# A change to a kernel

A Trainium2 kernel in raw Bass. Each change is traced through the code before it is run; then its result is given, and at the end why.

## The inputs

From the reference program:

~~~python
D_MODEL = 1024
BATCH = 1
SEQ = 256
DEPTH = 2
MEM_LEN = 256
BRANCH_W = D_MODEL
NH_M = 4
DV_M = BRANCH_W // NH_M
DQK_M = DV_M // 2
MLSTM_CHUNK = 64
CONV_K = 4
SGU_GROUPS = 4
SGU_CHUNK = 128
D_SGU = BRANCH_W
NH_X = 4
DH_X = BRANCH_W // NH_X
N_BRANCH = 3
DFF = 256 * ((8 * D_MODEL // 3 + 255) // 256)
N_NORMS = 7
EPS = 1e-6
NEG_INIT = -1e30
W_IN_SIZES = (2 * NH_M * DQK_M, NH_M * DV_M, NH_M * DV_M, NH_M, NH_M, D_SGU, D_SGU, NH_X * DH_X, N_BRANCH * BRANCH_W)
W_IN_COLS = sum(W_IN_SIZES)
GRID_W = 64
CTX_LEN = 256
NORM_EPS = 1e-6
FFN_DIM = 4 * D_MODEL
HEAD_DIM = 64
RWKV_DIM = D_MODEL // 2
RWKV_HEADS = RWKV_DIM // HEAD_DIM
DECAY_LORA = 64
AAA_LORA = 64
GATE_LORA = 128
RWKV_COLS = 3 * RWKV_DIM + DECAY_LORA + AAA_LORA + GATE_LORA
RWKV_GN_EPS = 64e-5
DIFF_V = 2 * HEAD_DIM
DIFF_HEADS = (D_MODEL // 2) // DIFF_V
DIFF_QK = DIFF_HEADS * 2 * HEAD_DIM
DIFF_COLS = 2 * DIFF_QK + DIFF_HEADS * DIFF_V
HYB_IN = RWKV_COLS + DIFF_COLS
Q_BLOCK = 128
def setup_inputs(seed=0):
    out = dict(first_inputs(seed))
    for name, value in second_inputs(seed + 1).items():
        if name != "x":
            out[name + "_2"] = value
    return out
def setup_inputs(seed=0):
    import zlib
    import numpy as np
    out = dict(_drawn_inputs(seed))
    spreads = {}
    factors = {'b_i': 8.0, 'norm_f_g_2': 3.006}
    for name, (base, spread) in spreads.items():
        noise = np.random.default_rng([zlib.crc32(name.encode()), seed]).standard_normal(out[name].shape)
        drawn = base * np.exp(spread * noise) if base else spread * noise
        out[name] = jnp.asarray(drawn.astype(out[name].dtype))
    for name, factor in factors.items():
        out[name] = (out[name] * factor).astype(out[name].dtype)
    return out
~~~

## The kernel

This version passes the check below. Parts that the changes do not touch are left out, as marked.

~~~python
import itertools
import math
from contextlib import ExitStack
import concourse.bass as bass
import numpy as np
from concourse import mybir
F32 = mybir.dt.float32
F32R = mybir.dt.float32r
ALU = mybir.AluOpType
ACT = mybir.ActivationFunctionType
AX = mybir.AxisListType.X
P = 128
# ... lines 13 to 28 left out
        self.block, self.nc = c.block, c.nc
        self.steps_done = c.ctx.enter_context(c.nc.semaphore(name))
# ... lines 31 to 33 left out
class Core:
    def __init__(self, nc, block, ctx):
        self.nc, self.block, self.ctx = nc, block, ctx
        self.steps_done = ctx.enter_context(nc.semaphore("steps_done"))
# ... lines 38 to 64 left out
        self.ps = ctx.enter_context(nc.psum_tensor("banks", [P, 8, BANK], F32))
# ... lines 66 to 128 left out
        at = self.steps
# ... lines 130 to 159 left out
    def split_input(self, x, hi, lo):
        at, made = self.steps, self.inputs_split
        pieces = [slice(k, k + KD // 4) for k in range(0, KD, KD // 4)]
        @self.block.scalar
        def _(s):
            s.wait_ge(self.steps_done, at)
            for piece in pieces:
                s.activation(hi[:, piece, :], x[:, piece, :], ACT.Copy).then_inc(self.input_hi_made, 1)
# ... lines 168 to 194 left out
    def hi_unit(self, s, u, chunk, unit, x=None):
        s.wait_ge(self.raw_arrived[u], chunk * 16 + 16)
        s.wait_ge(self.multiplied, unit + u + 1)
        last = s.activation(self.w_hi[:, u % 2, :], self.raw[:, u, :], ACT.Copy)
        if x is not None:
            last = s.activation(self.stage_hi(u, x), x, ACT.Copy)
# ... lines 201 to 203 left out
        last = v.tensor_tensor(self.w_lo[:, u % 2, :], self.raw[:, u, :], self.w_hi[:, u % 2, :].bitcast(F32),
                               ALU.subtract)
# ... lines 206 to 212 left out
    def split_unit(self, source, shape, x=None):
# ... lines 214 to 220 left out
        def _(s):
# ... lines 222 to 224 left out
            last = s.activation(hi, raw, ACT.Copy)
            if x is not None:
                last = s.activation(self.staged[:, n % RING, 0:1, :], x, ACT.Copy)
# ... lines 228 to 245 left out
    def gemm(self, count, source, shape, product, take_scalar, take_vector, after_scalar=False,
             finish=None, more=False, hold=None, tiles_made=None):
        nc, at, g0 = self.nc, self.steps, self.taken
        ahead, left, h0 = self.units_ahead, self.left_to_empty, self.next_half
        c0, m0 = self.chunks, self.chunks * UNITS
        pairs = (count - 1) // 2 if count >= 5 and not finish else 0
# ... lines 252 to 279 left out
        def _(pe):
# ... lines 281 to 291 left out
            if pairs:
                with pe.Fori(0, pairs) as i:
                    multiply(i * 2 + 1, 1)
                    multiply(i * 2 + 2, 0)
            for chunk in range(1 + 2 * pairs, count):
                multiply(chunk, chunk % 2)
        @self.block.scalar
        def _(s):
# ... lines 300 to 309 left out
            if pairs:
                with s.Fori(0, pairs) as i:
                    split_and_empty(i * 2 + 1, 1)
                    split_and_empty(i * 2 + 2, 0)
            for chunk in range(1 + 2 * pairs, count):
# ... lines 315 to 318 left out
        def _(v):
# ... lines 320 to 331 left out
            if pairs:
                with v.Fori(0, pairs) as i:
                    split_and_empty(i * 2 + 1, 1)
                    split_and_empty(i * 2 + 2, 0)
            for chunk in range(1 + 2 * pairs, count):
# ... lines 337 to 365 left out
    def gemm_token_major(self, tiles, count, source, width, take_scalar, take_vector, after_scalar=False,
                         more=False, hold=None, tiles_made=None):
# ... lines 368 to 392 left out
        nc, at = self.nc, self.steps
# ... lines 394 to 478 left out
    def take_rows(self, out, tiles):
        ps = self.ps
        @self.block.scalar
        def _(s):
            s.wait_ge(self.steps_done, self.steps)
            for t in range(tiles):
                last = s.activation(out[:, t, 0:BANK], ps[:, 2 * t, :], ACT.Copy)
# ... lines 486 to 493 left out
    def transposes(self, quads):
        ident, ps = self.ident, self.ps
        batches = [quads[n:n + 4] for n in range(0, len(quads), 4)]
        def banks_of(n, which):
            for b, (srcs, dst) in enumerate(batches[n]):
                if b % 2 == which:
                    m = srcs[0].shape[-1]
                    yield ps[0:m, n % 2 * 4 + b, 0:len(srcs) * P].rearrange("p (j t) -> p j t", t=P), dst
        for n in range(len(batches) + 1):
# ... lines 503 to 513 left out
            if n:
                @self.block.scalar
                def _(s):
                    s.wait_ge(self.steps_done, at)
                    for src, dst in banks_of(n - 1, 0):
                        last = s.activation(dst, src, ACT.Copy)
# ... lines 520 to 532 left out
    def input_from(self, x, hi, lo, tiles):
        self.split_first_weights()
        at, t0, made, ident = self.steps, self.inputs_transposed, self.inputs_split, self.ident
# ... lines 536 to 548 left out
        def _(s):
            s.wait_ge(self.steps_done, at)
            for n, (t, k) in enumerate(quads):
                s.wait_ge(self.input_transposed, t0 + n + 1)
                s.activation(place(hi, t, k), bank(n), ACT.Copy).then_inc(self.input_hi_made, 1)
# ... lines 554 to 684 left out
    c.after = c.sb("mask_row_after_column", [P, NT, SEQ])
# ... lines 686 to 724 left out
def copy_halves(c, dst):
    def scalar(i, half, s):
        last = None
        for n in dst.scalar:
            last = s.activation(dst.place(i, n), dst.bank(half * 4 + n), ACT.Copy)
        return last
    def vector(i, half, v):
        last = None
# ... lines 733 to 737 left out
    def __init__(self, c, place, banks, width=BANK):
# ... lines 739 to 741 left out
        self.bank = lambda b: c.ps[:, b, 0:width]
def token_copies(c, dst, tiles, width=BANK):
# ... lines 744 to 747 left out
        self.behind, self.parts, self.part = behind, parts, 0
# ... lines 749 to 752 left out
        self.emitted, self.numbers, self.banks = False, {}, None
class Stream:
# ... lines 755 to 813 left out
    def take(self, stretch):
        c, part = self.c, stretch.part
# ... lines 816 to 828 left out
        def _(v):
# ... lines 830 to 832 left out
            which = (part,) if stretch.parts > 1 else ()
            last = stretch.take_vector(v, stretch.banks, *which) if stretch.take_vector else None
# ... lines 835 to 902 left out
        for half in range(2) if u < full else (u % 2,):
# ... lines 904 to 960 left out
    for t, ch in enumerate(c.tile):
# ... lines 962 to 970 left out
    for t, ch in enumerate(c.tile):
# ... lines 972 to 980 left out
    for t, ch in enumerate(c.tile):
# ... lines 982 to 990 left out
    for t, ch in enumerate(c.tile):
        feature_major(c, ch, c.y[:, t, :], x, t, 2 * t)
    stream.split_ahead(3)
def feature_major(c, ch, y, x, t, banks):
# ... lines 995 to 999 left out
    for q in range(2):
# ... lines 1001 to 1010 left out
        def _(s):
            s.wait_ge(ch.turned, ch.turns + q + 1)
            s.activation(place(hi, q), bank(q), ACT.Copy).then_inc(ch.hi_made, 1)
# ... lines 1014 to 1068 left out
    ch = c.side
# ... lines 1070 to 1109 left out
    ch = c.side
# ... lines 1111 to 1133 left out
def mlstm(c, qk_t, v_tok, og, gates, lf, out, temps, stretches):
    heads, dv = 4, 256
    scale = float(P) ** -0.5
    ch, ps, sm = c.side, c.ps, c.small
# ... lines 1138 to 1157 left out
    def bank(first, h, cut=SEQ):
# ... lines 1159 to 1184 left out
    for t in range(NT):
# ... lines 1186 to 1232 left out
        def _(s):
            s.wait_ge(ch.steps_done, ch.steps)
            s.activation(s_t[:, 0:2, 0:n], four(4, n)[:, 0:2, :], ACT.Copy).then_inc(ch.steps_done, 1)
# ... lines 1236 to 1263 left out
        yield from group_norms(ch, [bank(6, h) for h in range(heads)], [y[:, h, :] for h in range(heads)], stats, mv,
                               rs, d2)
# ... lines 1266 to 1321 left out
    ch, ps, sm = c.side, c.ps, c.small
# ... lines 1323 to 1367 left out
def memory_attention(c, q_t, k_t, v_tok, out, p, p_t, stretch):
    heads, dh = 4, 256
    scale = float(dh) ** -0.5
    ch, ps = c.side, c.ps
# ... lines 1372 to 1376 left out
    for t in range(NT):
# ... lines 1378 to 1425 left out
        def _(s):
            s.wait_ge(ch.steps_done, ch.steps)
            s.activation(p_t[:, 0:2, :], four(6)[:, 0:2, :], ACT.Copy).then_inc(ch.steps_done, 1)
# ... lines 1429 to 1460 left out
def first_block(c, a):
# ... lines 1462 to 1505 left out
        ch, m = c.side, c.mod_pieces
        u, area = m % UNITS, m // UNITS - c.mod_groups
        slot = cols(z, c.mods_at[m], 2, BANK)
        bank, columns = 6 + area // 2, slice(area % 2 * SEQ, (area % 2 + 1) * SEQ)
# ... lines 1510 to 1522 left out
    def modulation_sums():
        ch, first, pieces = c.side, c.mod_groups, c.mod_pieces
# ... lines 1525 to 1529 left out
        def _(s):
            s.wait_ge(c.mods_multiplied, pieces)
            s.wait_ge(ch.steps_done, ch.steps)
            for i in range(count):
                last = s.activation(mod_rows[:, i, :], c.ps[:, 6 + i // 2, i % 2 * SEQ:(i % 2 + 1) * SEQ], ACT.Copy)
# ... lines 1535 to 1591 left out
        ch = c.side
# ... lines 1593 to 1613 left out
        ch = c.side
# ... lines 1615 to 1624 left out
    def feed_forward_streams(layer, which):
        w_gu, w_down = a["w_ffn_gu"][layer, which], a["w_ffn_down"][layer, which]
# ... lines 1627 to 1657 left out
        ch = c.side
# ... lines 1659 to 1703 left out
        ch = c.side
# ... lines 1705 to 1781 left out
    def mixing_stretches(layer, st, side):
# ... lines 1783 to 1788 left out
        def features_by(dst):
            def scalar(s, banks):
                return s.activation(dst, bank_features(c, banks), ACT.Copy)
# ... lines 1792 to 1796 left out
        def eight(s, banks):
            return s.activation(if_rows, c.ps[0:8, banks, 0:SEQ], ACT.Copy)
# ... lines 1799 to 1807 left out
        out += [rows_of(D, i, v_tok, ACT.Copy) for i in range(2)]
# ... lines 1809 to 1818 left out
        out += [Stretch(token_units(w_mkv, D + i * BANK), from_memory[1],
                        rows_by(v_mem[:, :, i * BANK:(i + 1) * BANK], ACT.Copy)) for i in range(2)]
        st["kv"] = out[-1]
        def gate(which, i):
            at = (2 * which + i) % 4
            def scalar(s, banks):
                if which == 2:
                    s.wait_ge(c.taken_by_vector, st[f"merge 0 {i}"].taken)
                return s.activation(gates[:, at, :, :], c.ps[:, banks:banks + 2, :], ACT.Sigmoid)
            return Stretch(token_units(w_in, 6 * D + 8 + which * D + i * BANK), token, scalar)
        def merge(which, i):
            gate = gates[:, (2 * which + i) % 4, :, :]
            total = merged[:, :, i * BANK:(i + 1) * BANK]
            def vector(v, banks):
                if which == 0:
# ... lines 1834 to 1838 left out
            def ready():
                name = ("y_m", "y_s", "y_x")[which]
# ... lines 1841 to 1845 left out
            return Stretch(token_units(w_branch[which], i * BANK), tokens_times(c, (more_in, more_in, x_in)[which]),
                           None, vector, ready=ready if i == 0 else None)
        out += [gate(which, i) for which in range(2) for i in range(2)]
        for which in range(3):
            if which == 1:
                out += [gate(2, i) for i in range(2)]
                st["gates"] = out[-1]
            out += [merge(which, i) for i in range(2)]
            for i in range(2):
                st[f"merge {which} {i}"] = out[i - 2]
            st[f"merge {which}"] = out[-1]
# ... lines 1857 to 1923 left out
        last = layer == DEPTH - 1
        columns = itertools.chain(modulation_sums(), modulation_groups(3, 0 if last else MOD_SLOTS + 3))
# ... lines 1926 to 1938 left out
HEADS, HD = 8, 64
# ... lines 1940 to 1962 left out
def shape_constants():
# ... lines 1964 to 1974 left out
    blockwise = np.concatenate([np.stack(merges, 1)[0:P // 2, :, 0:P // 2]] * 2, 0)
    tok = np.arange(SEQ)
    inv = np.float32(10000.0) ** (-np.arange(0, 32, 2, dtype=np.float32) / np.float32(32))
    row = (tok // 64).astype(np.float32)[:, None] * inv
    col = (tok % 64).astype(np.float32)[:, None] * inv
# ... lines 1980 to 1982 left out
    return {
        "pick": ((j % STRIP == t[:, 0:4] % 2) & (j // STRIP % 2 == t[:, 0:4] // 2)).reshape(P, 2, 2).astype(np.float32),
        "shifts": np.stack([shift, from_next, from_before], 1).astype(np.float32),
        "sums": np.stack([sum_forward, sum_backward, strictly_before, halves], 1).astype(np.float32),
        "blockwise": blockwise.astype(np.float32),
# ... lines 1988 to 2011 left out
def modulated_input(c, layer, which, tiles, y, hi, lo, stream=None):
    chains, ps = c.rows_chains[:tiles], c.ps
    ss = cols(c.small, 0, ROWS)
    xs = [(c.h, c.hc)[t // NT][:, t % NT, :] for t in range(tiles)]
    shift, scale = (c.mods[:, layer, (3 * which + n) * KD:(3 * which + n + 1) * KD, :] for n in range(2))
# ... lines 2017 to 2062 left out
    def parts(t, ch):
        tokens = slice(t * P, (t + 1) * P)
        @ch.block.scalar
        def _(s):
            s.wait_ge(ch.steps_done, ch.steps)
            s.activation(hi[:, :, tokens], features(t), ACT.Copy).then_inc(ch.steps_done, 1)
# ... lines 2069 to 2096 left out
class Gate:
# ... lines 2098 to 2108 left out
    def spread(self, banks, free):
# ... lines 2110 to 2122 left out
        def _(s):
            for seq in range(self.seqs):
                s.wait_ge(c.gates_multiplied, multiplied + seq + 1)
                s.activation(two_halves(self.dst[:, seq, :]), c.ps[:, banks + 2 * seq:banks + 2 * seq + 2, :],
                             ACT.Copy).then_inc(c.gates_spread, 1)
# ... lines 2128 to 2134 left out
    for t, ch in enumerate(c.rows_chains[:tiles]):
# ... lines 2136 to 2154 left out
class Mixing:
    def __init__(self, c, a):
# ... lines 2157 to 2162 left out
        self.blockwise = cols(c.arena, CONTEXT, 9, HD)
# ... lines 2164 to 2166 left out
        self.sums = c.future[:, :, :].rearrange("p a (b t) -> p (a b) t", t=P)
# ... lines 2168 to 2181 left out
        c.load(self.blockwise, a["blockwise"])
        c.load(self.sums, a["sums"])
# ... lines 2184 to 2193 left out
def mixed_tokens(c, m, ch, attended):
    ps, rows, quarter = c.ps, m.rows, Q_AT // 4
# ... lines 2196 to 2229 left out
        two = slice(seq * NT, (seq + 1) * NT)
# ... lines 2231 to 2256 left out
        for bank, src in ((0, low), (1, gd)):
# ... lines 2258 to 2268 left out
    def _(s):
        s.wait_ge(ch.steps_done, ch.steps)
        s.activation(m.low_t.rearrange("p a t -> p (a t)"), ps[:, 0, :], ACT.Copy).then_inc(ch.steps_done, 1)
# ... lines 2272 to 2304 left out
    def _(s):
# ... lines 2306 to 2308 left out
        s.activation(gates, ps[:, 0:4, :], ACT.Copy).then_inc(ch.steps_done, 1)
# ... lines 2310 to 2312 left out
def differential_attention(c, m, n, ch, attended):
    scale = HD ** -0.5
    ps, small, x_t = c.ps, c.small, cols_of(c.x_t)
    first_bank = 4 + 2 * n
# ... lines 2317 to 2322 left out
    at = 128 + 8 * n
# ... lines 2324 to 2358 left out
    def turned(srcs, dst):
        @ch.block.tensor
        def _(pe):
            pe.wait_ge(ch.steps_done, ch.steps)
            for t, src in enumerate(srcs):
                for i in range(4):
                    last = pe.transpose(ps[:, first_bank + t, i * P:(i + 1) * P], src[:, i * P:(i + 1) * P],
# ... lines 2366 to 2370 left out
        def _(s):
            s.wait_ge(ch.steps_done, ch.steps)
            s.activation(dst[:, :, 0:P], ps[:, first_bank, :].rearrange("p (i t) -> p i t", t=P),
                         ACT.Copy).then_inc(ch.steps_done, 1)
        @ch.block.vector
        def _(v):
            v.wait_ge(ch.steps_done, ch.steps)
            v.tensor_copy(dst[:, :, P:2 * P],
                          ps[:, first_bank + 1, :].rearrange("p (i t) -> p i t", t=P)).then_inc(ch.steps_done, 1)
# ... lines 2380 to 2383 left out
    for t in range(NT):
# ... lines 2385 to 2388 left out
        def _(s):
            s.wait_ge(ch.steps_done, ch.steps)
            s.activation(sw[:, :, 0, :], x[:, :, 1, :], ACT.Copy)
            s.activation(sw[:, :, 1, :], x[:, :, 0, :], ACT.Copy).then_inc(ch.steps_done, 1)
# ... lines 2393 to 2419 left out
    for tile in range(ROWS):
        for h in (2 * n, 2 * n + 1):
# ... lines 2422 to 2425 left out
            banks = ps[:, first_bank:first_bank + 2, 0:width]
            out = q[:, tile, h * P:(h + 1) * P]
            @ch.block.tensor
            def _(pe):
                pe.wait_ge(ch.steps_done, ch.steps)
                for i, (left, right) in enumerate(((qr_t, kr_t), (qp_t, kc_t)) if main else ((qc_t, kc_t),)):
                    for b in range(2):
                        half = slice(b * HD, (b + 1) * HD)
                        last = pe.matmul(ps[:, first_bank + b, i * SEQ:(i + 1) * SEQ], left[half, h, tokens],
# ... lines 2435 to 2480 left out
            def _(pe):
                pe.wait_ge(ch.steps_done, ch.steps)
                for j in range(keys):
                    last = pe.transpose(ps[:, first_bank, j * P:(j + 1) * P], p_all[:, 0, j * P:(j + 1) * P],
# ... lines 2485 to 2489 left out
            def _(s):
                s.wait_ge(ch.steps_done, ch.steps)
                s.activation(p_t[:, 0:keys, :], ps[:, first_bank, 0:width].rearrange("p (j t) -> p j t", t=P),
                             ACT.Copy).then_inc(ch.steps_done, 1)
# ... lines 2494 to 2496 left out
            def _(pe):
                pe.wait_ge(ch.steps_done, ch.steps)
                for j in range(keys):
                    last = pe.matmul(ps[:, first_bank + 1, 0:P], p_t[:, j, :],
# ... lines 2501 to 2505 left out
            def _(v):
                v.wait_ge(ch.steps_done, ch.steps)
                v.tensor_scalar(out, ps[:, first_bank + 1, 0:P], ratio[:, 0:1], None,
# ... lines 2509 to 2571 left out
def delta_rule_output(c, m, tile, ch, bonus, gain, shift, params, ready):
# ... lines 2573 to 2575 left out
    mine = bonus[:, 0, tile, :]
# ... lines 2577 to 2580 left out
    def _(v):
# ... lines 2582 to 2586 left out
        v.tensor_tensor(mine, mine, bonus[:, 1, tile, :], ALU.add).then_inc(ch.steps_done, 1)
# ... lines 2588 to 2590 left out
    def _(v):
        v.wait_ge(ch.steps_done, ch.steps)
        v.tensor_scalar(mean, mean, 1.0 / HD, None, ALU.mult)
        v.tensor_scalar(mine, mine, 0.5, None, ALU.mult).then_inc(ch.steps_done, 1)
# ... lines 2595 to 2621 left out
    def _(s):
        s.wait_ge(ch.steps_done, ch.steps)
        s.activation(ss, ss, ACT.Sqrt).then_inc(ch.steps_done, 1)
    @ch.block.vector
    def _(v):
        v.wait_ge(ch.steps_done, ch.steps)
        v.tensor_tensor(heads_of(square), heads_of(v_tok), over_width(mine), ALU.mult).then_inc(ch.steps_done, 1)
    ch.steps += 2
    yield
    @ch.block.vector
    def _(v):
        v.wait_ge(ch.steps_done, ch.steps)
        v.reciprocal(ss, ss)
        v.tensor_tensor(square, square, shift, ALU.add).then_inc(ch.steps_done, 1)
    ch.steps += 1
    yield
    @ch.block.vector
    def _(v):
        v.wait_ge(ch.steps_done, ch.steps)
        v.tensor_tensor(y_h, y_h, over_width(ss), ALU.mult).then_inc(ch.steps_done, 1)
    ch.steps += 1
    yield
    @ch.block.vector
    def _(v):
        v.wait_ge(ch.steps_done, ch.steps)
        v.tensor_tensor(y, y, gain, ALU.mult).then_inc(ch.steps_done, 1)
    ch.steps += 1
    yield
    @ch.block.vector
    def _(v):
        v.wait_ge(ch.steps_done, ch.steps)
        v.tensor_tensor(y, y, square, ALU.add).then_inc(ch.steps_done, 1)
    ch.steps += 1
    yield
    @ch.block.vector
    def _(v):
        v.wait_ge(ch.steps_done, ch.steps)
        v.tensor_tensor(y, y, g, ALU.mult).then_inc(ch.steps_done, 1)
    ch.steps += 1
    yield
def hybrid_mixer(c, a, out):
    m = Mixing(c, a)
    rows, ps, small, w = m.rows, c.ps, c.small, c.work
    c.gemm_token_major(range(ROWS), 6, column_chunks(a["hy_w_in_2"][0], 0), BANK,
                       *token_copies(c, rows, range(ROWS)), more=True, tiles_made=c.tiles_made)
    n = HYB - 6 * BANK
    c.gemm_token_major(range(ROWS), 1, column_chunks(a["hy_w_in_2"][0], 6 * BANK, n), n,
                       *token_copies(c, rows[:, :, 6 * BANK:], range(ROWS), n))
    c.loaded()
    kk, y_all, low_t, up, state, blockwise, sums = m.kk, m.y_all, m.low_t, m.up, m.state, m.blockwise, m.sums
    w0, a0, k_a, r_k = m.w0, m.a0, m.k_a, m.r_k
    r, k, v_tok = (rows[:, :, n * RW:(n + 1) * RW] for n in range(3))
    half_heads = HEADS // 2
    pairs = half_heads // 2
    half_width = half_heads * HD
    rate = math.exp(-0.5)
    bonus = cols(small, 32, 2, ROWS, HEADS)
    x_t = cols_of(c.x_t)
    pieces = [cols(w, 7168 + 512 * n, 512) for n in range(9)] + [m.k_k]
    pieces += [c.spare_lo[:, n * 512:(n + 1) * 512] for n in range(4)]
    pieces += [cols(x_t, 512 * n, 512) for n in range(8)]
    pieces += [c.raw[:, n // 2, n % 2 * 512:n % 2 * 512 + 512] for n in range(8)]
    gain, shift = pieces[28:30]
    def by_heads(x):
        return x.rearrange("p (h t) -> p h t", t=P)
    def by_bank(x):
        return x.rearrange("p (b i t) -> p b i t", b=2, i=pairs)
    def over_heads(mask):
        return mask.unsqueeze(1).unsqueeze(1).broadcast_to([P, 2, pairs, HD])
    def block(x, b, h):
        return x[b * HD:(b + 1) * HD, h % 2, h // 2, :]
    blocks = [(b ^ turn, 2 * i + b) for i in range(pairs) for turn in range(2) for b in range(2)]
    class Group:
        def __init__(self, d, q):
            self.d, self.q, n = d, q, 2 * d + q
            self.chain, self.pooled, self.pools = c.scans[n], c.pooled[n], 0
            self.columns = slice(half_width * q, half_width * (q + 1))
            self.first_bank = 2 * n
            mine = pieces[7 * n:7 * n + 7]
            self.alpha, self.rho = mine[0][:, 0:256], mine[0][:, 256:512]
# ... lines 2702 to 2710 stand in the diff
            self.sig_w, self.sig_a, self.kks, self.kmod, self.e_in, self.e_out, self.part = (
                cols(w, at + 256 * m, 256) for m in range(7))
            self.sigs = cols(w, at, 512)
            self.g1_t, self.g2_t, self.g3_t = (cols(w, at + 512 * m, half_heads, P) for m in range(3))
            self.r, self.u = self.part, mine[3][:, 0:256]
            self.ends = cols(small, 96 + 4 * n, pairs, 2)
            self.state = state[:, d, pairs * q:pairs * (q + 1), :]
        def bank(self, n, first=0, width=BANK, parts=P):
            return ps[0:parts, self.first_bank + n, first:first + width]
        def both(self, first, width):
            return ps[:, self.first_bank:self.first_bank + 2, first:first + pairs * width].rearrange(
                "p b (i t) -> p i b t", t=width)
        def by_banks(self, first):
            return ps[:, self.first_bank:self.first_bank + 2, first:first + pairs * HD].rearrange(
                "p b (i t) -> p b i t", t=HD)
# ... lines 2726 to 2731 stand in the diff
        def before(self, h):
            b = h % 2 * HD
            return self.state[b:b + HD, h // 2, :]
    def head(x, h):
        return x[:, h * HD:(h + 1) * HD]
    def in_pairs(x):
        return x.rearrange("p (i b) t -> p i b t", b=2)
    groups = [Group(d, q) for d in range(2) for q in range(2)]
    y_written, y_ends = {}, [[] for _ in range(ROWS)]
    def chunk(g, tile, first_of_scan):
        d, ch = g.d, g.chain
        strict, strict_t, incl_t = ((blockwise[:, 6, :], sums[:, 2, :], c.upto[:, :]) if d == 0 else
                                    (blockwise[:, 7, :], c.after[:, 0, 0:P], c.onward[:, :]))
        late, early = (1, 0) if d == 0 else (0, 1)
        late_rows, early_rows = (slice(b * HD, (b + 1) * HD) for b in (late, early))
        kk_g, r_g, k_g, v_g = (x[:, tile, g.columns] for x in (kk, r, k, v_tok))
        def pooled(engine):
            engine.wait_ge(g.pooled, g.pools)
        @ch.block.tensor
        def _(pe):
            pe.wait_ge(ch.steps_done, ch.steps)
            pe.matmul(g.bank(0, 0, 256), low_t[0:HD, tile, :], up[d][0:HD, g.columns], start=True, stop=True)
            pe.matmul(g.bank(1, 0, 256), low_t[HD:P, tile, :], up[d][HD:P, g.columns], start=True,
                      stop=True).then_inc(ch.steps_done, 1)
        ch.steps += 1
        yield
        @ch.block.vector
        def _(v):
            v.wait_ge(ch.steps_done, ch.steps)
            v.tensor_tensor(g.sig_w, g.bank(0, 0, 256), w0[d][:, g.columns], ALU.add)
            v.tensor_tensor(g.sig_a, g.bank(1, 0, 256), a0[d][:, g.columns], ALU.add).then_inc(ch.steps_done, 1)
        ch.steps += 1
        yield
        @ch.block.scalar
        def _(s):
            s.wait_ge(ch.steps_done, ch.steps)
            s.activation(g.sigs, g.sigs, ACT.Sigmoid).then_inc(ch.steps_done, 1)
        ch.steps += 1
        yield
        @ch.block.tensor
        def _(pe):
            pe.wait_ge(ch.steps_done, ch.steps)
            pe.matmul(g.bank(0, 0, 256), sums[:, d, :], g.sig_w, start=True, stop=True)
            for i in range(pairs):
                last = pe.matmul(g.bank(1, 2 * i, 2), g.sig_w[:, i * P:(i + 1) * P], sums[:, 3, 0:2], start=True,
                                 stop=True)
            last.then_inc(ch.steps_done, 1)
        @ch.block.vector
        def _(v):
            v.wait_ge(ch.steps_done, ch.steps)
            v.tensor_tensor(g.beta, kk_g, g.sig_a, ALU.mult)
            v.scalar_tensor_tensor(g.part, g.sig_a, -1.0, k_a[:, g.columns], ALU.add,
                                   ALU.mult).then_inc(ch.steps_done, 1)
        @ch.block.scalar
        def _(s):
            s.wait_ge(ch.steps_done, ch.steps)
            s.activation(g.kks, g.sig_w, ACT.Exp, scale=rate).then_inc(ch.steps_done, 1)
        ch.steps += 3
        yield
        @ch.block.scalar
        def _(s):
            s.wait_ge(ch.steps_done, ch.steps)
            s.activation(g.e_in, g.bank(0, 0, 256), ACT.Exp, scale=-rate)
            s.activation(g.e_out, g.bank(0, 0, 256), ACT.Exp, scale=rate)
            s.activation(g.ends, g.bank(1, 0, 4).rearrange("p (i e) -> p i e", e=2), ACT.Exp,
                         scale=-rate).then_inc(ch.steps_done, 1)
        @ch.block.vector
        def _(v):
            v.wait_ge(ch.steps_done, ch.steps)
            v.scalar_tensor_tensor(g.kmod, g.part, 1.0, k_g, ALU.add, ALU.mult).then_inc(ch.steps_done, 1)
        @ch.block.gpsimd
        def _(p):
            p.wait_ge(ch.steps_done, ch.steps)
            p.tensor_tensor(g.kks, g.kks, kk_g, ALU.mult).then_inc(g.pooled, 1)
        ch.steps += 2
        g.pools += 1
        yield
        @ch.block.gpsimd
        def _(p):
            p.wait_ge(ch.steps_done, ch.steps)
# ... lines 2812 to 2832 left out
        def _(pe):
            pe.wait_ge(ch.steps_done, ch.steps)
            for n, src in enumerate((g.alpha, g.rho, g.beta, g.kappa)):
                for i in range(pairs):
                    last = pe.transpose(g.bank(n // 2, n % 2 * 256 + i * P, P), src[:, i * P:(i + 1) * P],
                                        c.ident[:, :])
            last.then_inc(ch.steps_done, 1)
        ch.steps += 1
        yield
        @ch.block.scalar
        def _(s):
            s.wait_ge(ch.steps_done, ch.steps)
            s.activation(g.turned_ar, g.bank(0), ACT.Copy).then_inc(ch.steps_done, 1)
        @ch.block.vector
        def _(v):
            v.wait_ge(ch.steps_done, ch.steps)
            v.tensor_copy(g.turned_bk, g.bank(1)).then_inc(ch.steps_done, 1)
        ch.steps += 2
        yield
        def grams(pe, first, lhs, rhs):
            for h in range(half_heads):
                last = pe.matmul(g.bank(h % 2, first + h // 2 * P, P), lhs(h), rhs(h), start=True, stop=True)
            return last
        @ch.block.tensor
        def _(pe):
            pe.wait_ge(ch.steps_done, ch.steps)
            for i in range(pairs):
                for rows_of, columns_of, first in ((0, 0, 0), (1, 1, 0), (late, early, P)):
                    for h in (2 * i, 2 * i + 1):
                        pe.matmul(g.of_block(rows_of, h, first),
                                  g.row(g.turned_ar, 0, h)[:, rows_of * HD:(rows_of + 1) * HD],
                                  g.row(g.turned_bk, 0, h)[:, columns_of * HD:(columns_of + 1) * HD],
                                  start=True, stop=True)
            grams(pe, 256, lambda h: g.row(g.turned_bk, 1, h),
                  lambda h: g.row(g.turned_ar, 0, h)).then_inc(ch.steps_done, 1)
        @ch.block.vector
        def _(v):
            v.wait_ge(ch.steps_done, ch.steps)
            v.wait_ge(g.pooled, bonus_made)
            v.reduce_sum(bonus[:, d, tile, half_heads * g.q:half_heads * (g.q + 1)], heads_of(g.part, half_heads),
                         AX).then_inc(ch.steps_done, 1)
        ch.steps += 2
        yield
        def over_pairs(mask):
            return mask.unsqueeze(1).unsqueeze(1).broadcast_to([P, pairs, 2, P])
        @ch.block.vector
        def _(v):
            v.wait_ge(ch.steps_done, ch.steps)
            v.tensor_tensor(g.lower, g.by_banks(0), over_heads(strict), ALU.mult)
            v.tensor_copy(g.corner[late_rows], g.by_banks(P)[late_rows])
            v.tensor_tensor(in_pairs(g.g1_t), g.both(256, P), over_pairs(strict_t),
                            ALU.mult).then_inc(ch.steps_done, 1)
        ch.steps += 1
        def masked(n):
            @ch.block.gpsimd
            def _(p):
                p.wait_ge(ch.steps_done, ch.steps)
                p.tensor_tensor(g.level, g.lower, over_heads(blockwise[:, n, :]), ALU.mult).then_inc(g.pooled, 1)
            g.pools += 1
        masked(0)
        yield
        @ch.block.tensor
        def _(pe):
            pe.wait_ge(ch.steps_done, ch.steps)
            grams(pe, 0, lambda h: g.row(g.turned_bk, 0, h), lambda h: g.row(g.turned_ar, 1, h))
            grams(pe, 256, lambda h: g.row(g.turned_bk, 1, h),
                  lambda h: g.row(g.turned_ar, 1, h)).then_inc(ch.steps_done, 1)
        ch.steps += 1
        yield
        @ch.block.vector
        def _(v):
            v.wait_ge(ch.steps_done, ch.steps)
            v.tensor_tensor(in_pairs(g.g2_t), g.both(0, P), over_pairs(incl_t), ALU.mult)
            v.tensor_tensor(in_pairs(g.g3_t), g.both(256, P), over_pairs(incl_t), ALU.mult)
            pooled(v)
            v.tensor_tensor(g.inv, over_heads(blockwise[:, 8, :]), g.level, ALU.subtract).then_inc(ch.steps_done, 1)
        ch.steps += 1
        masked(1)
        yield
        @ch.block.tensor
# ... lines 2913 to 2927 stand in the diff
            @ch.block.tensor
            def _(pe):
# ... lines 2930 to 2937 stand in the diff
                masked(n + 1)
            yield
            @ch.block.scalar
            def _(s):
                s.wait_ge(ch.steps_done, ch.steps)
                s.mul(g.half, g.by_banks(256), -1.0).then_inc(ch.steps_done, 1)
            ch.steps += 1
            yield
            @ch.block.tensor
# ... lines 2947 to 2956 stand in the diff
            @ch.block.vector
            def _(v):
                v.wait_ge(ch.steps_done, ch.steps)
                if n < LEVELS - 2:
                    last = v.tensor_tensor(g.both_inverses, g.both_inverses,
                                           ps[:, g.first_bank:g.first_bank + 2, 0:256], ALU.add)
                else:
# ... lines 2964 to 2971 stand in the diff
        @ch.block.tensor
# ... lines 2973 to 2979 stand in the diff
        yield
# ... lines 2981 to 2994 stand in the diff
        ending = g.ends[:, :, 1 - d:2 - d].broadcast_to([P, pairs, HD])
        if not first_of_scan:
            @ch.block.vector
            def _(v):
                v.wait_ge(ch.steps_done, ch.steps)
                v.tensor_tensor(g.state, g.state, starts, ALU.mult).then_inc(ch.steps_done, 1)
        ch.steps += 1 if first_of_scan else 2
        yield
        @ch.block.scalar
        def _(s):
            s.wait_ge(ch.steps_done, ch.steps)
            s.activation(in_pairs(g.whole_inv_t)[early_rows].rearrange("p i b t -> p b i t")[:, :, :, late_rows],
                         g.by_banks(P)[early_rows], ACT.Copy).then_inc(ch.steps_done, 1)
        ch.steps += 1
        yield
        @ch.block.tensor
        def _(pe):
            pe.wait_ge(ch.steps_done, ch.steps)
            for h in range(half_heads):
                last = pe.matmul(g.bank(h % 2, h // 2 * HD, HD), g.g1_t[:, h, :], head(v_g, h), start=h < 2,
                                 stop=first_of_scan, skip_group_check=True)
            for h in range(0 if first_of_scan else half_heads):
                last = pe.matmul(g.bank(h % 2, h // 2 * HD, HD), g.row(g.turned_ar, 0, h), g.before(h), start=False,
                                 stop=True, skip_group_check=True)
            last.then_inc(ch.steps_done, 1)
        ch.steps += 1
        yield
        @ch.block.scalar
        def _(s):
            s.wait_ge(ch.steps_done, ch.steps)
            s.mul(g.r.rearrange("p (i b t) -> p i b t", i=pairs, b=2), g.both(0, HD), -1.0).then_inc(ch.steps_done, 1)
        ch.steps += 1
        yield
        @ch.block.tensor
        def _(pe):
            pe.wait_ge(ch.steps_done, ch.steps)
            for h in range(half_heads):
                last = pe.matmul(g.bank(0, 256 + h * HD, HD), g.whole_inv_t[:, h, :], head(g.r, h), start=True, stop=True)
            last.then_inc(ch.steps_done, 1)
        ch.steps += 1
        yield
        @ch.block.scalar
        def _(s):
            s.wait_ge(ch.steps_done, ch.steps)
            s.activation(g.u, g.bank(0, 256, 256), ACT.Copy).then_inc(ch.steps_done, 1)
        ch.steps += 1
        yield
        @ch.block.tensor
        def _(pe):
            pe.wait_ge(ch.steps_done, ch.steps)
            if not last_of_scan(g, tile):
                for i in range(pairs):
                    for left, right in ((g.beta, g.u), (g.kappa, v_g)):
                        for h in (2 * i, 2 * i + 1):
                            out = ps[h % 2 * HD:(h % 2 + 1) * HD, g.first_bank, 128 + i * HD:128 + (i + 1) * HD]
                            pe.matmul(out, head(left, h), head(right, h), start=left is g.beta, stop=left is g.kappa)
            for h in range(0 if first_of_scan else half_heads):
                pe.matmul(g.bank(h % 2, h // 2 * HD, HD), g.row(g.turned_ar, 1, h), g.before(h), start=h < 2,
                          stop=False, skip_group_check=True)
            for h in range(half_heads):
                out = g.bank(h % 2, h // 2 * HD, HD)
                pe.matmul(out, g.g2_t[:, h, :], head(g.u, h), start=first_of_scan and h < 2, stop=False,
                          skip_group_check=True)
                last = pe.matmul(out, g.g3_t[:, h, :], head(v_g, h), start=False, stop=True, skip_group_check=True)
            last.then_inc(ch.steps_done, 1)
        ch.steps += 1
        yield
        y_g = y_all[:, tile, g.columns].rearrange("p (i b t) -> p i b t", i=pairs, b=2)
        gained = g.bank(0, 128, 128).rearrange("p (i t) -> p i t", t=HD)
        other = y_written.get((tile, g.q))
        @ch.block.vector
        def _(v):
            v.wait_ge(ch.steps_done, ch.steps)
            if other is None:
                last = v.tensor_copy(y_g, g.both(0, HD))
            else:
                v.wait_ge(*other)
                last = v.tensor_tensor(y_g, y_g, g.both(0, HD), ALU.add)
            if last_of_scan(g, tile):
                pass
# ... lines 3075 to 3090 left out
    orders = (2, 3, 0, 1), (3, 2, 1, 0)
# ... lines 3092 to 3094 left out
        after, ahead = (slice(HD, P), slice(0, HD)) if g.d == 0 else (slice(0, HD), slice(HD, P))
# ... lines 3096 to 3108 left out
    attend, tiles = c.attend, c.rows_chains
# ... lines 3110 to 3128 left out
    after, ticks, late = None, 0, False
    while running:
        for s in list(running):
            if s in running and next(s, True):
# ... lines 3133 to 3136 left out
                if s in attention and not any(x in running for x in attention):
                    running.append(outputs())
                    late = True
        ticks += 1
        if late and after is not None and ticks >= after + STAGGER:
            running += [scan(g, chain_ends([mixing] + attend)) for g in groups[2:4]]
            late = False
# ... lines 3144 to 3184 left out
        columns = bass.ds(i * BANK, BANK)
# ... lines 3186 to 3227 left out
class StateSpaceInput:
    def __init__(self, c, a, parts, x):
# ... lines 3230 to 3240 left out
        at = {"xs": 0, "b": D_IN // P, "c": D_IN // P + SSD_G}
        self.sizes_turned = None
        whole, main = x, tuple(part[:, :, 0:SEQ] for part in x)
        def step_sizes(s, banks):
            return s.activation(self.dt_t, c.ps[0:SSD_HEADS, banks, :], ACT.Copy)
# ... lines 3246 to 3273 left out
    def taps_of(self, first, dst, bank, blocks, seqs):
        c, taps, conv_b = self.c, self.parts.taps, self.parts.conv_b
        def scalar(s, banks):
            for n in range(blocks):
# ... lines 3278 to 3280 left out
        def vector(v, banks, part=None):
# ... lines 3282 to 3299 left out
        c, ch = self.c, self.c.side
# ... lines 3301 to 3308 left out
    def rows(self):
        c, ch = self.c, self.c.side
        pairs = [(stretch, self.xs_t[:, 2 * i:2 * i + 2], self.xs[:, :, i * SEQ:(i + 1) * SEQ])
                 for i, stretch in enumerate(self.inputs)]
        pairs += [(stretch, self.b_t[:, 2 * i:2 * i + 2], self.b_tok[:, :, i * SEQ:(i + 1) * SEQ])
# ... lines 3314 to 3327 left out
        def _(s):
            s.wait_ge(ch.steps_done, ch.steps)
            s.activation(self.dt_raw.rearrange("p t h -> p (t h)"), c.ps[:, 7, 0:ROWS * SSD_HEADS],
                         ACT.Copy).then_inc(ch.steps_done, 1)
        ch.steps += 1
        self.sizes_turned = (ch.steps_done, ch.steps)
        for i, (stretch, src, dst) in enumerate(pairs):
# ... lines 3335 to 3352 left out
            def _(s):
                s.wait_ge(ch.steps_done, ch.steps)
                s.activation(dst[:, 0:NT], c.ps[:, banks, :].rearrange("p (t n) -> p t n", t=NT),
                             ACT.Copy).then_inc(ch.steps_done, 1)
# ... lines 3357 to 3369 left out
        c, ch = self.c, self.c.side
# ... lines 3371 to 3379 left out
        c, ch, raw, (t1, t2, t3) = self.c, self.c.steps_of_size, self.raw, self.temps
# ... lines 3381 to 3443 left out
        skip, last = 1, c.taken
# ... lines 3445 to 3450 left out
def ssd_mixer(c, a, out, parts, inputs):
    ps, small, w = c.ps, c.small, c.work
# ... lines 3453 to 3456 left out
    before = cols_of(c.future)[:, 2 * P:3 * P]
# ... lines 3458 to 3462 left out
    class Scan:
        def __init__(self, d, q):
            n = 2 * d + q
            self.chain, self.pooled, self.pools = c.scans[n], c.decays_spread[n], 0
            self.first_bank, self.q, self.other, self.first_rows = 2 * n, q, None, None
# ... lines 3468 to 3479 left out
        def bank(self, n):
            return ps[:, self.first_bank + n, :]
        def two_banks(self, width):
            return ps[:, self.first_bank:self.first_bank + 2, :].rearrange("p b (h d) -> p (b h) d", d=width)
    def chunk(g, tile, first, last_chunk):
        ch, main = g.chain, tile < NT
        tokens = slice(tile % NT * P, (tile % NT + 1) * P)
        start = ch.steps
        sums = range(0, 1) if first else range(1, 2) if last_chunk else range(0, 3)
        exs = slice(sums[0], sums[-1] + 1)
# ... lines 3490 to 3510 left out
        def _(pe):
            pe.wait_ge(ch.steps_done, start)
            for n in sums:
# ... lines 3514 to 3656 left out
    def in_turn(running, late, ticks):
        at = 0
        while running or late:
            if late and at == ticks:
                running, late = running + late, []
# ... lines 3662 to 3687 left out
    for t, ch in enumerate(c.tile):
# ... lines 3689 to 3703 left out
    for t, ch in enumerate(c.tile):
# ... lines 3705 to 3725 left out
        def _(s):
            s.wait_ge(ch.steps_done, ch.steps)
            for k in range(SSD_G):
                last = s.activation(y_t[:, k, t * P:(t + 1) * P], turned(k), ACT.Copy, scale=parts.gain[:, k:k + 1])
# ... lines 3730 to 3780 left out
        tiles = NT if last_layer else ROWS
# ... lines 3782 to 3794 left out
        banks = 4 * tokens // BANK
# ... lines 3796 to 3816 left out
        block = ctx.enter_context(nc.Block())
# ... lines 3818 to 3850 left out
        last = c.steps
# ... lines 3852 to 3876 left out
~~~

## The check

Each version is built for the chip and then run in the instruction-level simulator with its race detector on. The run must end, and the outputs must be finite and agree with the reference within bounds. A version can fail by a data race, a semaphore race, a deadlock, NaN or inf, wrong values, a read of memory that it has not written, or a refusal by the build. The simulator fills memory that was never written with NaN and refuses most reads of bytes that still belong to an earlier tile.

## Change 1, to the kernel above

~~~diff
--- before.py
+++ after.py
@@ -2702,9 +2702,8 @@
             self.beta, self.kappa = mine[1][:, 0:256], mine[1][:, 256:512]
             self.turned_ar, self.turned_bk = mine[2], mine[3]
             self.level, self.half = (by_bank(mine[0][:, 256 * m:256 * m + 256]) for m in range(2))
-            self.both_inverses = mine[4].rearrange("p (b m) -> p b m", b=2)
-            self.inv, self.inv_t = (self.both_inverses[:, :, P * m:P * m + P].rearrange("p b (i t) -> p b i t", i=pairs)
-                                    for m in range(2))
+            self.both_inverses = mine[4].rearrange("p (n m) -> p n m", n=2)
+            self.inv_t, self.inv = (by_bank(mine[4][:, 256 * m:256 * m + 256]) for m in range(2))
             self.whole_inv_t = by_heads(mine[5])
             self.lower, self.corner = (by_bank(mine[6][:, 256 * m:256 * m + 256]) for m in range(2))
             at = 1792 * n
@@ -2726,6 +2725,8 @@
         def of_block(self, b, h, first):
             at = first + h // 2 * HD
             return ps[b * HD:(b + 1) * HD, self.first_bank + h % 2, at:at + HD]
+        def sums(self, which):
+            return by_bank(ps[:, self.first_bank + which, 0:256])
         def row(self, turned, which, h):
             b = h % 2 * HD
             return turned[b:b + HD, which * 256 + h // 2 * P:which * 256 + (h // 2 + 1) * P]
@@ -2913,15 +2914,17 @@
         def _(pe):
             pe.wait_ge(ch.steps_done, ch.steps)
             for b, h in blocks:
-                last = pe.matmul(g.of_block(b, h, P), block(g.inv, b, h), blockwise[b * HD:(b + 1) * HD, 8, :],
-                                 start=True, stop=True)
+                one = blockwise[b * HD:(b + 1) * HD, 8, :]
+                pe.matmul(block(g.sums(0), b, h), block(g.inv, b, h), one, start=True, stop=True)
+                last = pe.matmul(block(g.sums(1), 1 - b, h), one, block(g.inv, b, h), start=True, stop=True)
             last.then_inc(ch.steps_done, 1)
         ch.steps += 1
         yield
         @ch.block.scalar
         def _(s):
             s.wait_ge(ch.steps_done, ch.steps)
-            s.activation(g.inv_t, g.by_banks(P), ACT.Copy).then_inc(ch.steps_done, 1)
+            s.activation(g.both_inverses, ps[:, g.first_bank:g.first_bank + 2, 0:256],
+                         ACT.Copy).then_inc(ch.steps_done, 1)
         ch.steps += 1
         yield
         for n in range(1, LEVELS - 1):
@@ -2930,8 +2933,8 @@
                 pooled(pe)
                 pe.wait_ge(ch.steps_done, ch.steps)
                 for b, h in blocks:
-                    last = pe.matmul(g.of_block(b, h, 256), block(g.level, b, h), block(g.inv_t, b, h), start=True,
-                                     stop=True)
+                    last = pe.matmul(g.of_block(1 - b, h, 256), block(g.level, b, h), block(g.inv_t, b, h),
+                                     start=True, stop=True)
                 last.then_inc(ch.steps_done, 1)
             ch.steps += 1
             if n + 1 < LEVELS - 1:
@@ -2947,10 +2950,9 @@
             def _(pe):
                 pe.wait_ge(ch.steps_done, ch.steps)
                 for b, h in blocks:
-                    pe.matmul(g.of_block(b, h, P), block(g.inv, b, h), block(g.half, b, h), start=True, stop=True)
-                for b, h in blocks:
-                    last = pe.matmul(g.of_block(b, h, 0), block(g.half, b, h), block(g.inv, b, h), start=True,
-                                     stop=True)
+                    inv, half = block(g.inv, 1 - b, h), block(g.half, 1 - b, h)
+                    pe.matmul(block(g.sums(0), b, h), inv, half, start=True, stop=True)
+                    last = pe.matmul(block(g.sums(1), 1 - b, h), half, inv, start=True, stop=True)
                 last.then_inc(ch.steps_done, 1)
             ch.steps += 1
             yield
@@ -2964,8 +2966,8 @@
                     for b in range(2):
                         part = slice(b * HD, (b + 1) * HD)
                         v.tensor_tensor(in_pairs(g.whole_inv_t)[part].rearrange("p i b t -> p b i t")[:, :, :, part],
-                                        g.inv_t[part], g.by_banks(P)[part], ALU.add)
-                    last = v.tensor_tensor(g.inv, g.inv, g.by_banks(0), ALU.add)
+                                        g.inv_t[part], g.sums(0)[part], ALU.add)
+                    last = v.tensor_tensor(g.inv, g.inv, g.sums(1), ALU.add)
                 last.then_inc(ch.steps_done, 1)
             ch.steps += 1
             yield
@@ -2973,7 +2975,7 @@
         def _(pe):
             pe.wait_ge(ch.steps_done, ch.steps)
             for h in range(half_heads):
-                last = pe.matmul(g.of_block(early, h, 0), block(g.corner, late, h),
+                last = pe.matmul(g.of_block(late, h, 0), block(g.corner, late, h),
                                  g.whole_inv_t[late_rows, h, late_rows], start=True, stop=True)
             last.then_inc(ch.steps_done, 1)
         ch.steps += 1
@@ -2981,14 +2983,14 @@
         @ch.block.scalar
         def _(s):
             s.wait_ge(ch.steps_done, ch.steps)
-            s.mul(g.half[early_rows], g.by_banks(0)[early_rows], -1.0).then_inc(ch.steps_done, 1)
+            s.mul(g.half[late_rows], g.by_banks(0)[late_rows], -1.0).then_inc(ch.steps_done, 1)
         ch.steps += 1
         yield
         @ch.block.tensor
         def _(pe):
             pe.wait_ge(ch.steps_done, ch.steps)
             for h in range(half_heads):
-                last = pe.matmul(g.of_block(early, h, P), block(g.inv, early, h), block(g.half, early, h), start=True,
+                last = pe.matmul(g.of_block(early, h, P), block(g.inv, late, h), block(g.half, late, h), start=True,
                                  stop=True)
             last.then_inc(ch.steps_done, 1)
         starts = g.ends[:, :, d:d + 1].broadcast_to([P, pairs, HD])
~~~

### Trace

**Step 1. Hunks.**
- H1: `both_inverses` becomes `[P, n=2, 256]` over `mine[4]`; `inv_t` is columns 0:256 and `inv` is 256:512, each `by_bank` (b=2, i=2, t=64).
- H2: new `g.sums(which)`: bank `first_bank + which`, columns 0:256, viewed `by_bank`.
- H3: the first matmuls write `sums(0)` at half b and `sums(1)` at half 1-b; ScalarE copies both banks into `both_inverses`.
- H4: the level matmul writes `of_block(1 - b, h, 256)`.
- H5: update matmuls read halves 1-b and write `sums(0)` at half b, `sums(1)` at half 1-b.
- H6: the last-level adds read `sums(0)` and `sums(1)`.
- H7: the corner product goes to `of_block(late, h, 0)`.
- H8: `g.half[late_rows]`; the final matmul reads `inv` and `half` at half `late`.

No semaphore or step count changes.

**Step 2. Constants.** HEADS=8, half_heads=4, pairs=2, HD=64. `blocks` = (b^turn, 2i+b) in issue order: (0,0),(1,1),(1,0),(0,1),(0,2),(1,3),(1,2),(0,3). `block(x,b,h)` = partitions b·64:(b+1)·64, index [h%2, h//2]. In `sums(w)` that is bank first_bank+w, columns (h%2)·128+(h//2)·64. In `of_block` the bank is first_bank + h%2.

**Step 3. H1, H2 layout.** `both_inverses[:,0,:]` = `inv_t` and `[:,1,:]` = `inv`. `ps[:, first_bank:first_bank+2, 0:256]` is `sums(0)` then `sums(1)`. The unchanged add `both_inverses += ps[...0:256]` therefore pairs inv_t with sums(0) and inv with sums(1), with column order (b,i,t) on both sides. `Group.sums` is a method, so the closure variable `sums` is not shadowed. The layouts agree.

**Step 4. H3 values.** `g.inv` is first written by `v.tensor_tensor(g.inv, over_heads(blockwise[:, 8, :]), g.level, subtract)` under the new view, on all partitions, and PE waits on `steps_done` after it. The first matmul gives inv.T @ one, as before, into sums(0) half b. The second gives one.T @ inv_b into sums(1) half 1-b, so inv is stored with halves swapped. That equals inv if slot 8 is the identity. Its construction is left out, but `inv = slot 8 − level` and its old use to form `inv_t` fit only the identity. Eight (b,h) pairs cover both halves × four column blocks of each bank, so the copy reads written PSUM only.

**Step 5. H3, do row tiles share a bank?** The Trainium skill, "TensorE: Matmul & The Clock Gate", states that the row tile comes from the operands' start partition and the column tile from the output's start partition, and that different row tiles run concurrently. Sequence (row, bank, output half), bank relative to first_bank:
- (0,0): A row 0, bank 0, half 0, columns 0:64; B row 0, bank 1, half 1.
- (1,1): A row 64, bank 0, half 1, columns 128:192; B row 64, bank 1, half 0.
- (1,0): A row 64, bank 0, half 1; B row 64, bank 1, half 0.
- (0,1): A row 0, bank 0, half 0; B row 0, bank 1, half 1.
- Last, (0,3): A row 0, bank 0, half 0, columns 192:256.

Both row tiles now write each bank. In bank 0, row 0 always writes partitions 0:64 and row 64 writes 64:128; in bank 1 it is reversed. The Trainium skill, "PSUM — Partial Sum Buffer", gives the measured collision of two row tiles as one bank × quadrant, while quoting the vendor's broader per-bank wording. No quadrant is written by two row tiles within this step. Whether sharing a bank is itself new is tested next.

**Step 6. The old pattern.** The old `of_block(b,h,P)` issued (row 0, bank 0), (row 64, bank 1), (row 64, bank 0), (row 0, bank 1): two row tiles in one bank, on different halves, two instructions apart with no wait. H3 has A(0,0) and A(1,1) in bank 0, also two apart, on different halves. Adjacent matmuls of different row tiles: B(0,0) bank 1 then A(1,1) bank 0; B(1,0) bank 1 then A(0,1) bank 0. These are always different banks. Under the quadrant rule, `b` versus `1 - b` keeps them apart.

**Step 7. H4.** Operands `level` and `inv_t` are both at half b, so their start partitions match. The output goes to column tile 1-b, bank h%2, columns 256+(h//2)·64. Sequence: row 0→bank 0 half 1; row 64→bank 1 half 0; row 64→bank 0 half 0; row 0→bank 1 half 1. Within each bank each half has one row tile. `s.mul(g.half, g.by_banks(256), -1.0)` copies partition for partition, so `half` is swapped: half_b sits at 1-b. Columns 256:384 are fully written. `start=True` clears bits only, and each matmul overwrites.

**Step 8. H5.** `inv, half` at 1-b are the logical inv_b and half_b, both at the same partitions. A = inv_b.T @ half_b goes to sums(0) half b, matching unswapped `inv_t`; this is the old `of_block(b,h,P)` product. B = half_b.T @ inv_b goes to sums(1) half 1-b, matching swapped `inv`. Rows: (0,0): A row 64→bank 0 half 0, B row 64→bank 1 half 1; (1,1): A row 0→bank 0 half 1, B row 0→bank 1 half 0. Bank 0 half 0 and bank 1 half 1 belong to row 64 only; the other two belong to row 0 only. Across steps the owner of a quadrant changes (H4 had row 64 on bank 0 half 0 and row 0 on bank 1 half 1), but `pe.wait_ge(ch.steps_done, ch.steps)` follows the ScalarE step, which waited for the last H4 matmul's increment. Matmuls complete in order.

**Step 9. Loop trips and H6.** For n=1 and middle n the add updates both views; the next H4 reads inv_t at b, which is consistent. On the last trip, `inv_t[part] + sums(0)[part]` has shape [64,2,2,64], the same as `by_banks(P)[part]`, with one PSUM input. `inv += sums(1)` stays swapped. The two vector instructions touch disjoint SBUF.

**Step 10. H7, H8.** d=0: late=1, early=0. corner and `whole_inv_t` are read at rows 64:128, with output at partitions 64:128, columns 0:128 of banks h%2, from a single row tile. `half[late_rows]` reads exactly those. The final matmul needs inv_early, which the swap placed at half 1-early = late; `block(g.inv, late, h)` and `block(g.half, late, h)` share partitions. The output `of_block(early,h,P)` is what the unchanged copy reads as `by_banks(P)[early_rows]`. For d=1 the halves mirror. `half` and `level` occupy different columns of `mine[0]`, so GpSimd's `masked` write is unaffected.

**Step 11. Other engines on these banks.** Before H3, vector reads of `both(0,P)` and `both(256,P)` precede the incrementing `inv` subtract in the same step, as in the old version. H3 now writes columns 0:256 of the same two banks behind the same wait. ScalarE's overwrite of `inv` waits for the last matmul reading it. Lines 2812 to 2832 and 3075 to 3090 are left out; nothing printed shows another reader of `inv`.

**Step 12. Weighing.** Values are consistent under the half swap, every read is written first, and all operand pairs share start partitions. The riskiest new accesses are the interleaved matmuls of two row tiles into `sums(0)` and `sums(1)`. They are closed by `block(g.sums(1), 1 - b, h)` against `block(g.sums(0), b, h)`, which give each bank × half one row tile. A per-bank conflict report is the remaining risk. The version should pass.

Verdict before the run: it passes the check (chance of passing: 82 in 100).

### Result

The version passed the check. It also gave the right result on a Trainium2 chip.

## Why change 1 passed

A near version failed with a data race:

~~~text
PsumBankConflict: PSUM bank conflict (core 0): PE WRITE(banks) and the earlier PE WRITE(banks) both use PSUM bank 0, partitions 64-95, and nothing orders them: the earlier instruction is PE instruction #10708 and engine PE is only synchronized with PE instructions through #10698. PSUM collision: two Tensor Engine matmuls from different row tiles (stationary operands at SBUF partitions 0 and 64, tiling mode 64x64) write the same PSUM bank quadrant (partitions 64-127 and 64-127) without ordering. The PE array runs different row tiles of one tiling mode concurrently; on trn2 this is NRT error 1004 (PSUM_COLLISION) at 4 or more fp32 columns per matmul and silently wrong sums at 1-2 columns.
[cut]
~~~

From that version to this one (the hunks that bear on the fault; 2 others are left out):

~~~diff
--- before.py
+++ after.py
@@ -2727,4 +2726,6 @@
             at = first + h // 2 * HD
             return ps[b * HD:(b + 1) * HD, self.first_bank + h % 2, at:at + HD]
+        def sums(self, which):
+            return by_bank(ps[:, self.first_bank + which, 0:256])
         def row(self, turned, which, h):
             b = h % 2 * HD
@@ -2915,6 +2916,6 @@
             for b, h in blocks:
                 one = blockwise[b * HD:(b + 1) * HD, 8, :]
-                pe.matmul(g.of_block(b, h, P), block(g.inv, b, h), one, start=True, stop=True)
-                last = pe.matmul(g.of_block(1 - b, h, 0), one, block(g.inv, b, h), start=True, stop=True)
+                pe.matmul(block(g.sums(0), b, h), block(g.inv, b, h), one, start=True, stop=True)
+                last = pe.matmul(block(g.sums(1), 1 - b, h), one, block(g.inv, b, h), start=True, stop=True)
             last.then_inc(ch.steps_done, 1)
         ch.steps += 1
@@ -2951,6 +2952,6 @@
                 for b, h in blocks:
                     inv, half = block(g.inv, 1 - b, h), block(g.half, 1 - b, h)
-                    pe.matmul(g.of_block(b, h, P), inv, half, start=True, stop=True)
-                    last = pe.matmul(g.of_block(1 - b, h, 0), half, inv, start=True, stop=True)
+                    pe.matmul(block(g.sums(0), b, h), inv, half, start=True, stop=True)
+                    last = pe.matmul(block(g.sums(1), 1 - b, h), half, inv, start=True, stop=True)
                 last.then_inc(ch.steps_done, 1)
             ch.steps += 1
~~~

The weak spot is the pair of matmuls that each `(b, h)` of `blocks` now issues with no wait between trips. Both take operands from one half, and one writes output half `b`, the other half `1 - b`. The Trainium skill, "PSUM — Partial Sum Buffer", states the deciding rule: two TensorE writes from different row tiles of one tiling mode into one bank × quadrant collide. The near version's message states the same rule.

The near version sent the pair to `g.of_block(b, h, P)` and `g.of_block(1 - b, h, 0)`, both in bank `first_bank + h % 2`. In the first loop, trip (0,0) has row tile 0 write partitions 64-127 of bank 0, and trip (1,0) has row tile 64 write the same partitions, in other columns. This is likely the pair reported ("stationary operands at SBUF partitions 0 and 64", bank 0); the update loop has the same fault.

`block(g.sums(0), b, h)` and `block(g.sums(1), 1 - b, h)` choose the bank by product, not by head. Within a step each bank's half then has one row tile. The original kernel was protected because, in the loops over `blocks`, `of_block(b, h, ...)` wrote the half its operands came from. The new `inv_t, inv` view and the `g.sums` reads follow this layout. The chip run also gave the right result.

The trace in hindsight. Two details are false, and neither bears on the verdict. Step 8 lists bank 0 half 0 as a quadrant whose owner changes after H4, but row 64 writes it in both H4 and H5; only the halves of bank 1 change owner. Step 9 counts two vector instructions on the last trip, where there are three: one for each `b` and the add into `g.inv`. Step 5 decided it: the table of row tile, bank and half showed "No quadrant is written by two row tiles within this step", and step 8 repeated this for the update loop. The result settles the doubt left in step 12: the check let two row tiles share a bank on different halves, and the near version's message names the quadrant as the unit. Step 4 inferred the identity in `blockwise[:, 8, :]` from left-out lines, and step 11 rested on left-out lines for other readers of `inv`; the correct outputs agree with both.

To carry over. When matmuls whose operands start at partitions 0 and 64 are issued without a wait and some outputs move to the other half, list row tile, bank and output partitions for every matmul of the step. Among matmuls of one tiling mode with no wait or explicit drain between them, each bank × quadrant must be written by one row tile only; disjoint columns do not separate them.
